# A change to a kernel

A Trainium2 kernel in Tile. Each change is traced through the code before it is run; then its result is given, and at the end why.

## The inputs

From the reference program:

~~~python
D_MODEL = 1024
BATCH = 1
SEQ = 256
DEPTH = 1
MEM_LEN = 256
SSD_HEADS = 16
SSD_HEAD_DIM = 64
SSD_INNER = SSD_HEADS * SSD_HEAD_DIM
SSD_GROUPS = 4
SSD_STATE = 128
SSD_CONV = 4
SSD_CHUNK = 128
SSD_XBC = SSD_INNER + 2 * SSD_GROUPS * SSD_STATE
ATT_HEADS = 16
ATT_HEAD_DIM = 64
ATT_WIDTH = ATT_HEADS * ATT_HEAD_DIM
KV_RANK = 256
IDX_HEADS = 16
IDX_DIM = 64
TOPK_MAX = 256
Q_BLOCK = 128
MEM_HEADS = 4
MEM_HEAD_DIM = D_MODEL // MEM_HEADS
D_FF = 2816
ALPHA = (2.0 * DEPTH) ** 0.25
BETA = (8.0 * DEPTH) ** -0.25
LN_EPS = 1e-5
RMS_EPS = 1e-6
IN_SPLITS = (D_MODEL, D_MODEL, SSD_INNER, SSD_XBC, SSD_HEADS,
             ATT_WIDTH, KV_RANK, IDX_HEADS * IDX_DIM, IDX_DIM, IDX_HEADS)
D_IN = 2 * D_MODEL + SSD_INNER + SSD_XBC + SSD_HEADS + ATT_WIDTH + KV_RANK + IDX_HEADS * IDX_DIM + IDX_DIM + IDX_HEADS
_first_inputs = first_inputs
_narrow_inputs = first_inputs
DEPTH_2 = 2
CHUNK = 64
N_A_LAYERS = DEPTH_2 // 2
N_B_LAYERS = DEPTH_2 - N_A_LAYERS
TOP_K = 2
def setup_inputs(seed=0):
    out = dict(first_inputs(seed))
    for name, value in second_inputs(seed + 1).items():
        if name != "x":
            out[name + "_2"] = value
    for name, value in third_inputs(seed + 2).items():
        if name != "x":
            out[name + "_3"] = value
    return out
def setup_inputs(seed=0):
    import zlib
    import numpy as np
    out = dict(_drawn_inputs(seed))
    spreads = {}
    factors = {'q_norm_a_3': 8.0,
     'k_norm_a_3': 8.0,
     'q_norm_b_3': 8.0,
     'k_norm_cmp_3': 8.0,
     'k_norm_sel_3': 8.0,
     'k_norm_win_3': 8.0,
     'cmp_pos_k_3': 8.0,
     'cmp_pos_v_3': 6.624}
    for name, (base, spread) in spreads.items():
        noise = np.random.default_rng([zlib.crc32(name.encode()), seed]).standard_normal(out[name].shape)
        drawn = base * np.exp(spread * noise) if base else spread * noise
        out[name] = jnp.asarray(drawn.astype(out[name].dtype))
    for name, factor in factors.items():
        out[name] = (out[name] * factor).astype(out[name].dtype)
    return out
~~~

## The kernel

This version passes the check below. Parts that the changes do not touch are left out, as marked.

~~~python
import math
from contextlib import ExitStack
from functools import partial
import numpy as np
import concourse.bass as bass
import concourse.tile as tile
from concourse import mybir
F32 = mybir.dt.float32
F32R = mybir.dt.float32r
I32 = mybir.dt.int32
U8 = mybir.dt.uint8
AF = mybir.ActivationFunctionType
OP = mybir.AluOpType
AX = mybir.AxisListType
PSUM = bass.MemoryType.PSUM
S = 256
D = 1024
NEG = -1e30
class K:
    def __init__(self, tc, ctx, inp):
        self.tc, self.nc, self.inp = tc, tc.nc, inp
        pool = lambda name, bufs, **kw: ctx.enter_context(tc.tile_pool(name=name, bufs=bufs, **kw))
        self.raw = pool("raw", 4)
        self.wh = pool("wh", 4)
        self.wl = pool("wl", 4)
        self.big = pool("big", 12)
        self.work = pool("work", 1)
        self.small = pool("small", 3)
        self.const = pool("const", 1)
        self.mm = pool("mm", 3, space=PSUM)
        self.ps = pool("ps", 5, space=PSUM)
# ... lines 32 to 38 stand in the diff
            t = self.const.tile(list(src.shape), F32, name="c_" + name)
            if queue is not None:
                queue.dma_start(t, src)
            else:
                self.load(t, src)
            self.consts[name] = t
        return self.consts[name]
    def u8(self, dtype=F32, name="u8"):
# ... lines 47 to 53 left out
    def w(self, kb, shape=None, dtype=F32, name="w"):
        t = self.work.tile([128, 256 * kb], dtype, name=name, tag=f"w{kb}", bufs={1: 7, 2: 4, 4: 5}[kb])
        if shape is None or len(shape) == 1:
            return t if shape is None else t[:, :shape[0]]
        names = "abcd"[:len(shape)]
        return t[:, :int(np.prod(shape))].rearrange(f"p ({' '.join(names)}) -> p {' '.join(names)}", **dict(zip(names, shape)))
    def bcast(self, src, n, name):
        t = self.w(1 if n <= 256 else 4, [n], F32, name)
        self.load(t, bass.AP(tensor=src.tensor, offset=src.offset, ap=[[0, 128], [1, n]]))
        return t
    def load(self, dst, src):
        if self.mark is None:
            self.nc.sync.dma_start(dst, src)
        else:
            with self.tc.issue_after(self.mark.ins):
                self.nc.sync.dma_start(dst, src)
    def split(self, H, L, src):
        self.nc.scalar.copy(H, src)
        self.nc.vector.tensor_tensor(L, src, H, op=OP.subtract)
# ... lines 73 to 78 stand in the diff
        for c0, m in segs:
            if callable(w):
                self.mark = w(rv[:, :, o:o + m], k0, g, c0, m)
            else:
# ... lines 83 to 97 stand in the diff
            f()
    def evacuate(self, todo):
        self.flush()
        self.pend = [f for f in [f() for f in todo] if callable(f)]
    @staticmethod
    def extent(blk):
        return (blk[0][0], sum(m for _, m in blk)) if isinstance(blk, list) else blk
    def linear(self, xs, w, cols, evac, tiles=2, rows=128):
        nc = self.nc
        kn = len(xs)
        for blk in cols:
            segs = blk if isinstance(blk, list) else [blk]
            n = sum(m for _, m in segs)
            sub = [(c, min(512, n - c)) for c in range(0, n, 512)]
            acc = [[self.mm.tile([128, 512], F32, name="mm") for _ in sub] for _ in range(tiles)]
            step = 8 if n <= 256 else min(4, 2048 // n)
            group = 8 if tiles == 2 else step
            starts = [0] + list(range(kn % group or group, kn, group))
            for k0, k1 in zip(starts, starts[1:] + [kn]):
                g = k1 - k0
                ws = []
                for j in range(0, g, step):
                    ws += self.weights(w, k0 + j, min(step, g - j), blk)
                for t in range(tiles):
                    for j in range(g):
                        h, l = (v[:, t, :rows] for v in xs[k0 + j])
                        first, last = k0 + j == 0, k0 + j == kn - 1
                        wh, wl = ws[j]
                        for i, (c, m) in enumerate(sub):
                            p = acc[t][i][:rows, :m]
                            nc.tensor.matmul(p, h, wh[:, c:c + m], start=first, stop=False)
                            nc.tensor.matmul(p, h, wl[:, c:c + m], start=False, stop=False)
                        for i, (c, m) in enumerate(sub):
                            nc.tensor.matmul(acc[t][i][:rows, :m], l, wh[:, c:c + m], start=False, stop=last)
            col = lambda i: segs[i][0] if len(segs) == len(sub) else segs[0][0] + sub[i][0]
            self.evacuate([partial(evac, t, col(i), sub[i][1], acc[t][i][:rows, :sub[i][1]]) for t in range(tiles) for i in range(len(sub))])
    def linear_t(self, xs, w, cols, evac, pairs=False):
        nc = self.nc
        kn = len(xs)
        for blk in cols:
            c0, n = self.extent(blk)
            m = n // 128
            acc = [self.mm.tile([128, 2, 256], F32, name="mm") for _ in range((m + 1) // 2)]
            for k0 in range(0, kn, 4):
                g = min(4, kn - k0)
                ws = self.weights(w, k0, g, blk)
                for i in range(m):
                    s = slice(i * 128, i * 128 + 128)
                    o = acc[i // 2][:, i % 2].rearrange("p (t n) -> p t n", t=2)
                    for j in range(g):
                        h, l = xs[k0 + j]
                        k = k0 + j
                        wh, wl = ws[j]
                        first = k == 0 and i % 2 == 0
                        nc.tensor.matmul(o, wh[:, s], h, start=first, stop=False, skip_group_check=True)
                        nc.tensor.matmul(o, wh[:, s], l, start=False, stop=False, skip_group_check=True)
                        nc.tensor.matmul(o, wl[:, s], h, start=False, stop=(k == kn - 1), skip_group_check=True)
            if pairs:
                self.evacuate([partial(evac, c0 + i * 256, acc[i]) for i in range(m // 2)])
            else:
                self.evacuate([partial(evac, c0 + i * 128, acc[i // 2][:, i % 2]) for i in range(m)])
# ... lines 159 to 161 left out
    def transpose_split(self, src, t, out, c0, n, pool=None):
        nc = self.nc
        ident = self.const_in("ident")
        for c in range(0, n, 4):
            m = min(4, n - c)
            p = (pool or self.ps).tile([128, 4, 128], F32, name="ps" if pool is None else "mm")
            for j in range(m):
                nc.tensor.transpose(p[:, j], src[:, (c + j) * 128:(c + j + 1) * 128], ident)
            a = c0 + c
            H, L = out
            self.split(H[:, t, a:a + m], L[:, t, a:a + m], p[:, :m])
    def split_tokens(self, x, n=8, pool=None):
        out = [(self.operand("xh"), self.operand("xl")) for _ in range((n + 7) // 8)]
        for t in range(2):
            for i, o in enumerate(out):
                m = min(8, n - 8 * i)
                self.transpose_split(x[:, t, i * 1024:i * 1024 + m * 128], t, o, 0, m, pool)
        return self.pairs(out, n)
# ... lines 180 to 182 left out
    def rstd(self, out, var, eps, scale=1.0):
        nc = self.nc
        r, n = var.shape
        v = self.small.tile([128, n], F32, name=f"var{n}")[:r]
        if scale == 1.0:
            nc.vector.tensor_scalar(v, var, eps, None, op0=OP.add)
        else:
            nc.vector.tensor_scalar(v, var, scale, eps, op0=OP.mult, op1=OP.add)
        nc.gpsimd.tensor_tensor(out, v, self.mhalf[:r].to_broadcast([r, n]) if n > 1 else self.mhalf[:r], op=OP.pow)
    def setup(self):
# ... lines 193 to 197 left out
        one = self.const.tile([128, 1], F32, name="ones")
        self.nc.gpsimd.memset(one, 1.0)
        self.ones = one.to_broadcast([128, 128])
        self.nc.scalar.copy(self.small.tile([128, 1], F32, name="first"), one)
# ... lines 202 to 206 left out
    def normalize(self, r, stats, eps, gb, out):
        nc = self.nc
        g, b = gb
        mv = self.small.tile([128, 2], F32, name="mv")
        nc.vector.bn_aggr(mv, stats)
        rs = self.small.tile([128, 1], F32, name="rs")
        self.rstd(rs, mv[:, 1:2], eps)
        for c in range(0, D, 512):
            o = slice(c, c + 512)
            nc.vector.scalar_tensor_tensor(r[:, o], r[:, o], mv[:, 0:1], g[:, o], op0=OP.subtract, op1=OP.mult)
            nc.vector.scalar_tensor_tensor(out[:, o], r[:, o], rs, b[:, o], op0=OP.mult, op1=OP.add)
# ... lines 218 to 229 left out
    def ffn(self, xs, w_in, w_out, hidden, make):
        nc = self.nc
        n = hidden // 128
        tiles = [(self.operand("hh"), self.operand("hl")) for _ in range((n + 7) // 8)]
        for c0 in range(0, hidden, 512):
            w = min(512, hidden - c0)
            sg = self.w(4, [2, 512], name="sg")
            def gate(t, c, m, p):
# ... lines 238 to 256 left out
    def silu(self, out, x, n, scale=None, half=0.5):
        nc = self.nc
        t = self.work.tile([128, 512], F32, name="tanh", bufs=2)[:, :n]
        nc.scalar.activation(t, x, AF.Tanh, scale=half)
# ... lines 261 to 267 left out
        nc.scalar.activation(out, x, AF.Tanh, scale=half)
# ... lines 269 to 288 left out
def attend64(k, t, q, key, addend, value, finish, more=None):
# ... lines 290 to 325 left out
def dsa(k, xs, sm, w_in, kv_norm_w, w_uk, w_uv):
# ... lines 327 to 347 left out
    for t in range(2):
        c = sm[:, t, 16:272]
        junk = k.w(1, name="junk")
        ss = k.small.tile([128, 1], F32, name="ss")
        nc.vector.scalar_tensor_tensor(junk, c, 1.0, c, op0=OP.mult, op1=OP.mult, accum_out=ss)
        rs = k.small.tile([128, 1], F32, name="rs")
        k.rstd(rs, ss, 1e-6, 1.0 / 256)
        nc.vector.scalar_tensor_tensor(c, c, rs, kvw, op0=OP.mult, op1=OP.mult)
# ... lines 356 to 379 left out
    later = k.const_in("spos")
# ... lines 381 to 445 left out
def ssd(k, sm, xc, sz, dt_bias, a_log, d_skip, norm_w):
    nc = k.nc
    ident, tri = k.const_in("ident"), k.const_in("tri")
    small = lambda name, shape=(2, 16): k.small.tile([128] + list(shape), F32, name=name, bufs=1)
    dtb, al, ds = small("dtb", (16,)), small("al", (16,)), small("ds", (16,))
    for t, src in ((dtb, dt_bias), (al, a_log), (ds, d_skip)):
        k.load(t, bass.AP(tensor=src.tensor, offset=src.offset, ap=[[0, 128], [1, 16]]))
    raw = small("raw")
# ... lines 454 to 532 left out
    nw = k.bcast(norm_w, D, "nw")
    for t in range(2):
        ss = k.small.tile([128, 4], F32, name="ss4")
        rs = k.small.tile([128, 4], F32, name="rs4")
        for g in range(4):
            o = slice(g * 256, g * 256 + 256)
            nc.vector.tensor_tensor(y[:, t, o], y[:, t, o], sz[:, t, o], op=OP.mult)
            junk = k.w(1, name="junk")
# ... lines 541 to 589 left out
        p = k.mm.tile([128, 2, 256], F32, name="mm")
# ... lines 591 to 609 left out
def hybrid_layer(k, x, a):
# ... lines 611 to 613 left out
    norm = lambda n: k.layer_norm_params(w(n + "_g"), w(n + "_b"))
# ... lines 615 to 618 left out
    xs = k.split_tokens(x1)
    w_in = w("w_in")
# ... lines 621 to 644 left out
    mv = k.tok("mv")
# ... lines 646 to 652 left out
    x3 = k.tok("x3")
    memory_xattn(k, k.split_tokens(x2), mkt, mv, w("w_mq"), w("w_mo"), k.residual_norm(x2, alpha, 1e-5, norm("ln3"), x3),
                 lambda: values(1536, 2048))
    x4 = k.tok("x4")
# ... lines 657 to 659 left out
def retention(k, xs, w_in, w_out, evac):
# ... lines 661 to 677 left out
    k.linear_t(xs, w_in, blocks(0, 1024), rotate(q), pairs=True)
    k.linear_t(xs, w_in, blocks(1024, 2048), rotate(kk), pairs=True)
# ... lines 680 to 689 left out
    def gated(t, c, n, g):
# ... lines 691 to 694 left out
        o = slice(h % 2 * 512, h % 2 * 512 + 512)
# ... lines 696 to 699 left out
        mv = k.small.tile([128, 2], F32, name="mv")
        rs = k.small.tile([128, 1], F32, name="rs")
        nc.vector.bn_stats(s, p)
        nc.vector.bn_aggr(mv, s)
        k.rstd(rs, mv[:, 1:2], 1e-5)
        y = k.w(2, [512], F32, "ry")
        nc.vector.tensor_scalar(y, p, mv[:, 0:1], rs, op0=OP.subtract, op1=OP.mult)
        nc.vector.tensor_tensor(y, y, sg, op=OP.mult)
        return lambda: k.transpose_split(y, t, ys[h // 2], h % 2 * 4, 4)
    k.linear(xs, w_in, blocks(4096, 6144), gated)
    k.flush()
    k.linear(k.pairs(ys, 16), w_out, blocks(0, 1024), evac)
def stick_breaking(k, xs, w_kv, w_q, w_out, evac):
    nc = k.nc
    rtri, sneg = (k.load_rows(k.inp["c_" + n], 1, n) for n in ("nrtri", "sneg"))
    spos = k.const_in("spos")
    kt, qt, v = k.act8(F32, "sk"), k.act8(F32, "sq"), k.tok("sv")
    values = lambda c0, c1: k.linear(xs, w_kv, blocks(c0, c1), lambda t, c, n, p: nc.scalar.copy(v[:, t, c - 1024:c - 1024 + n], p))
# ... lines 718 to 720 left out
    def evac_q(c, p):
        last[:] = [nc.scalar.activation(qt[:, c // 128], p, AF.Copy, scale=0.125)]
# ... lines 723 to 726 left out
    s0, s1 = slice(0, 128), slice(128, 256)
    es = [k.u8(F32, "sbe")[:, :4 * 384].rearrange("p (h n) -> p h n", n=384) for _ in range(4)]
    for h in range(16):
        o = slice(64 * (h % 2), 64 * (h % 2) + 64)
# ... lines 731 to 738 left out
        nc.scalar.activation(a, a, AF.Exp, scale=-1.0)
# ... lines 740 to 742 left out
        nc.vector.tensor_tensor(d, d, spos[:, None, :].to_broadcast([128, 2, 128]), op=OP.mult)
# ... lines 744 to 746 left out
        nc.vector.tensor_tensor(e[:, 128:384].rearrange("p (m n) -> p m n", m=2), p[:, 128:384].rearrange("p (m n) -> p m n", m=2),
                                sneg[:, None, :].to_broadcast([128, 2, 128]), op=OP.add)
# ... lines 749 to 751 left out
    for h0 in range(0, 16, 4):
        po = k.ps.tile([128, 2, 256], F32, name="ps")
        for h in range(h0, h0 + 4):
            o = slice(64 * (h % 2), 64 * (h % 2) + 64)
            e = es[h // 4][:, h % 4]
            po_h = po[o, (h - h0) // 2]
            hv = slice(h * 64, h * 64 + 64)
# ... lines 759 to 761 left out
        c = slice(h0 // 2, h0 // 2 + 2)
        k.split(ys[0][0][:, :, c], ys[0][1][:, :, c], po.rearrange("p c (t n) -> p t c n", t=2))
    k.linear(k.pairs(ys, 8), w_out, blocks(0, 1024), evac)
CAP = 96
CAPS = [96] * 5 + [64] * 3
PAIRS = [(0, 5), (1, 6), (2, 7), (3, 4)]
LEAD = 4
def expert(k, pool, xg, o, cap, w_in, w_out, hidden, evac, first=None, midway=None):
# ... lines 770 to 773 left out
    hs = [k.u8(F32, "eh")[:, :16 * cap].rearrange("p (c t) -> p c t", c=16) for _ in range(2)]
# ... lines 775 to 778 left out
    def accumulators():
        name = "mm" if pool is k.mm else "ps"
        return [pool.tile([128, 512], F32, name=name) for _ in range(groups)]
# ... lines 782 to 784 left out
        for c in range(m):
            nc.tensor.transpose(p[:, c], h[0:64, c * 128:c * 128 + 128], ident[0:64, 0:64])
        dst = hidden_units(c0 // 128, 2 * m)[:, :, g * 32:g * 32 + 32].rearrange("p (s c) t -> p c s t", s=2)
        nc.vector.tensor_copy(dst, p.rearrange("p c (s t) -> p c s t", s=2))
    pend = []
    def flush():
        for f in pend:
            f()
# ... lines 793 to 799 stand in the diff
    for c0 in starts:
        w = min(1024, hidden - c0)
        sub = w // 2
        acc = accumulators()
        per = 1024 // w
        for c in range(0, 8, per):
            raw = piece().rearrange("p (k g n) -> p k g n", k=per, g=2)
            for i in range(per):
                src = w_in[(c + i) * 128:(c + i) * 128 + 128].rearrange("p (g n) -> p g n", g=2)[:, :, c0:c0 + w]
                k.mark = nc.sync.dma_start(raw[:, i], src)
            for g in range(groups):
                for i in range(per):
                    for j in range(4):
                        nc.tensor.matmul(acc[g][32 * j:32 * j + 32, :sub], xg[:, c + i, o + 32 * g:o + 32 * g + 32],
                                         raw[:, i, j // 2, j % 2 * sub:j % 2 * sub + sub], start=(c + i == 0), stop=(c + i == 7),
                                         tile_position=(0, 32 * j), skip_group_check=True)
            if c + per == 2:
                flush()
            if c + per == 8:
                for g in range(groups):
                    h = k.wl.tile([128, 1024], F32, name="wl")[:, :512]
                    nc.scalar.activation(h[64:128, :sub], acc[g][0:64, :sub], AF.Silu)
                    nc.vector.tensor_tensor(h[0:64, :sub], h[64:128, :sub], acc[g][64:128, :sub], op=OP.mult)
                    pend.append(partial(turn, g, h, c0, sub))
# ... lines 824 to 827 left out
    for i in range(0, n, 2):
        raw = piece().rearrange("p (g n) -> p g n", g=2)
        k.mark = nc.sync.dma_start(raw, w_out[i * 128:i * 128 + 256].rearrange("(g p) n -> p g n", p=128))
        for g in range(groups):
            for j in range(4):
                c = i + j // 2
                nc.tensor.matmul(acc[g][32 * j:32 * j + 32], hidden_units(c)[:, 0, 32 * g:32 * g + 32],
                                 raw[:, j // 2, j % 2 * 512:j % 2 * 512 + 512], start=(i == 0), stop=(i == n - 2),
# ... lines 836 to 843 left out
def moe(k, x, xs, w_router, w_in, w_out, y, before_rest):
# ... lines 845 to 847 left out
    iota = k.load_rows(k.inp["c_iota"], 1, "iota")
    low = k.load_rows(k.inp["c_low"], 1, "low")
    hidden = w_out.shape[1]
    small = lambda name, shape=(2, 8), dtype=F32: k.small.tile([128] + list(shape), dtype, name=name, bufs=1)
    wr = k.w(1, [8, 8], F32, "wr")
    k.load(wr, w_router.rearrange("(c p) e -> p c e", p=128))
    wrh, wrl = k.w(1, [8, 8], F32R, "wrh"), k.w(1, [8, 8], F32R, "wrl")
    k.split(wrh, wrl, wr)
# ... lines 856 to 869 left out
    sel, gate = small("sel"), small("gate")
    a, b = k.w(1, [2, 8, 8], F32, "cmp"), k.w(1, [2, 8, 8], F32, "cmp")
    others = lg[:, :, None, :].to_broadcast([128, 2, 8, 8])
    own = lg[:, :, :, None].to_broadcast([128, 2, 8, 8])
    nc.vector.tensor_tensor(a, others, own, op=OP.is_gt)
    nc.vector.tensor_tensor(b, others, own, op=OP.is_equal)
    nc.vector.tensor_tensor(b, b, low.rearrange("p (a b) -> p a b", a=8)[:, None].to_broadcast([128, 2, 8, 8]), op=OP.mult)
# ... lines 877 to 881 left out
    nc.vector.tensor_tensor(gate, lg, mx[:, :, None].to_broadcast([128, 2, 8]), op=OP.subtract)
    nc.scalar.activation(gate, gate, AF.Exp)
    nc.vector.tensor_tensor(gate, gate, sel, op=OP.mult)
    nc.vector.tensor_reduce(ss, gate, axis=AX.X, op=OP.add)
    nc.vector.reciprocal(ss, ss)
    nc.vector.tensor_tensor(gate, gate, ss[:, :, None].to_broadcast([128, 2, 8]), op=OP.mult)
# ... lines 888 to 891 left out
    slot = small("slot")
    nc.vector.scalar_tensor_tensor(slot, sel, -1e4, p[:, 0:16].rearrange("p (t e) -> p t e", t=2), op0=OP.mult, op1=OP.add)
    nc.vector.tensor_scalar(slot, slot, 9999.0, None, op0=OP.add)
# ... lines 895 to 898 left out
    rows = lambda v: v[:, :, None].to_broadcast([128, 8, 8])
    cols = lambda v: v[:, None, :].to_broadcast([128, 8, 8])
# ... lines 901 to 905 left out
    nc.vector.tensor_tensor(a[:, 0], cols(length), rows(length), op=OP.is_gt)
    nc.vector.tensor_tensor(b[:, 0], cols(length), rows(length), op=OP.is_equal)
# ... lines 908 to 910 left out
    at = k.w(1, [8, 8], F32, "at")
    nc.vector.tensor_tensor(at, cols(rank), rows(eight), op=OP.is_equal)
    def ordered(name, v):
        a, out = square(), small(name)
        for t in range(2):
            nc.vector.tensor_tensor(a[:, t], at, cols(v[:, t]), op=OP.mult)
        nc.vector.tensor_reduce(out, a, axis=AX.X, op=OP.add)
        return out
    slots, gates = ordered("slots", slot), ordered("gates", gate)
    a = square()
    nc.vector.tensor_tensor(a[:, 0], at, cols(eight), op=OP.mult)
    number = small("number", (8,), I32)
    with nc.allow_low_precision("small whole numbers"):
        nc.vector.tensor_reduce(number, a[:, 0], axis=AX.X, op=OP.add)
    caps, beyond, over = small("caps", (8,)), small("beyond", (8,)), small("over", (1,))
    for i, cap in enumerate(CAPS):
        if i == 0:
            nc.vector.tensor_scalar(caps, at[:, 0], float(cap), None, op0=OP.mult)
        else:
# ... lines 930 to 938 stand in the diff
    for t in range(2):
        k.split(xt[0][:, t], xt[1][:, t], x[:, t])
    def pick(P, o, cap, col, off):
        for t in range(2):
            nc.vector.tensor_scalar(P[:, t, o:o + cap], iota[:, off:off + cap], col(t), None, op0=OP.is_equal)
    def gather(P, n):
        xg = k.u8(F32, "xg")[:, :8 * n].rearrange("p (c n) -> p c n", c=8)
        for c in range(0, 8, 2):
            p = k.ps.tile([128, 2, 256], F32, name="ps")
            for j in range(2):
                for i in range(2):
                    for t in range(2):
                        nc.tensor.matmul(p[:, j, :n], xt[i][:, t, (c + j) * 128:(c + j) * 128 + 128], P[:, t, :n],
                                         start=(i + j + t == 0), stop=(i + t == 2), skip_group_check=True)
            nc.scalar.copy(xg[:, c:c + 2], p[:, :, :n])
        return xg
    def back(P, o, cap):
        pt = k.w(1, [2, 128], F32R, "pback")
        p = k.ps.tile([128, 2, 128], F32, name="ps")
        for t in range(2):
            nc.tensor.transpose(p[:cap, t], P[:, t, o:o + cap].bitcast(F32), ident)
        nc.any.tensor_copy(pt[:cap], p[:cap])
        return pt
    def dense(P, w):
        def first(h):
            sg = k.w(4, [2, 512], F32, "sg")
            parts = [k.w(4, [2, 512], F32R, n) for n in ("dh", "dl")]
            def gate(t, c, m, p):
                nc.scalar.activation(sg[:, t], p, AF.Silu)
            def up(t, c, m, p):
                nc.vector.tensor_tensor(sg[:, t], sg[:, t], p, op=OP.mult)
                k.split(parts[0][:, t], parts[1][:, t], sg[:, t])
            k.linear(xs, w, [(0, 512)], gate)
            k.linear(xs, w, [(hidden, 512)], up)
            p = k.ps.tile([128, 4, CAP], F32, name="ps")
            for c in range(4):
                for i in range(2):
                    for t in range(2):
                        nc.tensor.matmul(p[:, c], parts[i][:, t, c * 128:c * 128 + 128], P[:, t, 0:CAP],
                                         start=(c + i + t == 0), stop=(i + t == 2), skip_group_check=True)
            nc.scalar.copy(h[:, 0:4], p)
        return first
    stats = small("mstats", (2, 2, 6))
    def run(pool, xg, o, cap, wi, wo, pt, g, last, first=None, midway=None):
        made = []
        def evac(i, p):
            if not made:
                made.append(k.w(4, [2, 512], F32, "res"))
            res = made[0]
            odd = k.wh.tile([128, 1024], F32, name="wh")[:, :512]
            nc.scalar.copy(odd[:64], p[64:128])
            for c in range(2):
                nc.vector.tensor_tensor(res[32 * i:32 * i + 32, c], odd[32 * c:32 * c + 32], p[32 * c:32 * c + 32], op=OP.add)
        yield from expert(k, pool, xg, o, cap, wi, wo, hidden, evac, first, midway)
        f = [v.tile([128, 1024], F32R, name=m).rearrange("p (c n) -> p c n", c=2) for v, m in ((k.wh, "wh"), (k.wl, "wl"))]
        k.split(f[0][:cap], f[1][:cap], made[0][:cap])
        for c in range(2):
            for t in range(2):
                q = k.ps.tile([128, 512], F32, name="ps")
                for i in range(2):
                    nc.tensor.matmul(q, pt[:cap, t], f[i][:cap, c], start=(i == 0), stop=(i == 1))
                o = slice(c * 512, c * 512 + 512)
                nc.vector.scalar_tensor_tensor(y[:, t, o], q, g(t), y[:, t, o], op0=OP.mult, op1=OP.add)
                if last:
                    nc.vector.bn_stats(stats[:, t, c], y[:, t, o])
    def pair(two):
        P = k.w(2, [2, sum(CAPS[r] for r in two)], F32R, "P")
        o = 0
        pts = []
        for r in two:
            pick(P, o, CAPS[r], lambda t: slots[:, t, r:r + 1], 0)
            pts.append(back(P, o, CAPS[r]))
            o += CAPS[r]
        return P, gather(P, o), pts
    def numbered(r):
        with tc.issue_after(k.mark.ins):
            e = nc.values_load(number[0:1, r:r + 1], engines=[mybir.EngineType.SP], min_val=0, max_val=7)
# ... lines 1016 to 1023 stand in the diff
        for i, r in enumerate(two):
# ... lines 1025 to 1052 stand in the diff
    nc = k.nc
    w = lambda n: a[n + "_2"]
    alpha = 4.0 ** 0.25
    norm = lambda n, i: k.layer_norm_params(w(n + "_g")[i], w(n + "_b")[i])
    x1 = k.tok("x1")
    retention(k, k.split_tokens(x), w("ret_w_in")[0], w("ret_w_out")[0], k.residual_norm(x, alpha, 1e-5, norm("ln_mix", 0), x1))
    x2 = k.tok("x2")
    k.ffn(k.split_tokens(x1), w("ffn_w_in")[0], w("ffn_w_out")[0], 2816,
          lambda: k.residual_norm(x1, alpha, 1e-5, norm("ln_ffn", 0), x2))
    x3 = k.tok("x3")
    stick_breaking(k, k.split_tokens(x2), w("sb_w_kv"), w("sb_w_q")[0], w("sb_w_out")[0],
                   k.residual_norm(x2, alpha, 1e-5, norm("ln_mix", 1), x3))
    y = k.tok("moe_y")
# ... lines 1066 to 1079 stand in the diff
    tab = k.small.tile([33, 16], F32, name="rel", bufs=1)
    nc.gpsimd.memset(tab, 1.0)
    k.load(tab[:32], rel_bias)
    hot = k.w(2, [384], F32, "hot")
    k.load(hot[:33], k.inp["c_buckets"])
    p = k.ps.tile([128, 512], F32, name="ps")
    nc.tensor.matmul(p[:16, :384], tab, hot[:33], start=True, stop=True)
    row = k.w(2, [384], F32, "brow")
    nc.vector.tensor_copy(row[:16], p[:16, :384])
    dram = nc.dram_tensor("bias_rows", [128, 16, 384], F32, kind="Internal").ap()
    nc.scalar.dma_start(dram.rearrange("p h n -> h p n"), row[:16, None, :].to_broadcast([16, 128, 384]))
    return dram
def windows(k, kv2, pc):
# ... lines 1093 to 1097 left out
    parts = k.w(4, [2, 16, 32], F32R, "wins")
    k.split(parts[:, 0], parts[:, 1], win.rearrange("p m g c -> p m (g c)"))
    return [(parts[:, 0, m:m + 1], parts[:, 1, m:m + 1]) for m in range(16)]
def compress(k, xs, w1, w2):
    nc = k.nc
    hid = k.w(1, name="hid")
    k.linear(xs, w1, [(0, 256)], lambda t, c, n, p: nc.scalar.activation(hid[:32], p, AF.Gelu_apprx_tanh), tiles=1, rows=32)
# ... lines 1105 to 1112 left out
def third_params(k, a):
    nc = k.nc
    w = lambda n: a[n + "_3"][0]
    gr = k.w(1, [2, 64], F32, "gr")
    for i, n in enumerate(("q_norm_a", "k_norm_a", "q_norm_b", "k_norm_sel", "k_norm_win")):
        k.load(gr[i:i + 1], bass.AP(tensor=w(n).tensor, offset=w(n).offset, ap=[[0, 1], [0, 2], [1, 64]]))
    p = k.ps.tile([128, 512], F32, name="ps")
    nc.tensor.transpose(p[:, :5], gr[:5].rearrange("p a b -> p (a b)"), k.const_in("ident")[:5, :5])
    gains = k.small.tile([128, 5], F32, name="gains", bufs=1)
    nc.vector.tensor_copy(gains, p[:, :5])
    for i in (0, 2):
        nc.vector.tensor_scalar(gains[:, i:i + 1], gains[:, i:i + 1], 0.125, None, op0=OP.mult)
    pos = []
    for n in ("cmp_pos_k", "cmp_pos_v"):
        pr = k.w(1, [128], F32, "pr")
        k.load(pr[:16], w(n).rearrange("(m l) d -> m (l d)", l=2))
        p = k.ps.tile([128, 512], F32, name="ps")
        nc.tensor.transpose(p[:, :16], pr[:16], k.const_in("ident")[:16, :16])
# ... lines 1131 to 1144 stand in the diff
    return each, (k.pairs([parts], 8),) + tuple([v[:, t:t + 1] for t in range(2)] for v in (rs, half))
def third_block(k, x, a, rows, params, entry, out):
    nc = k.nc
    w = lambda n: a[n + "_3"][0]
    ident = k.const_in("ident")
    w_in = w("w_in")
    gains, pos = params
    xs, rms, hrms = entry
    def inv_norm(t, p, n):
        sq = k.w(2, [n, 64], F32, "sq")
        nc.scalar.activation(sq, p.rearrange("p (h d) -> p h d", d=64), AF.Square, scale=rms[t])
        ss, rs = k.small.tile([128, n], F32, name=f"hss{n}"), k.small.tile([128, n], F32, name=f"hrs{n}")
        nc.vector.tensor_reduce(ss, sq, axis=AX.X, op=OP.add)
        k.rstd(rs, ss, 1e-6, 1.0 / 64)
        return rs
    def to_features(n, dst, t, gain):
# ... lines 1161 to 1164 left out
        nc.scalar.activation(dst[:, :, t * 128:t * 128 + 128], p[:, :m], AF.Copy, scale=gain)
    def normed(dst, gain):
        def evac(t, c, m, p):
            n = k.w(2, [512], F32, "hn")
            nc.scalar.activation(n, p, AF.Copy, scale=rms[t])
            rs = inv_norm(t, p, 8)
            def rest():
                v = n.rearrange("p (h d) -> p h d", d=64)
                nc.vector.tensor_tensor(v, v, rs[:, :, None].to_broadcast([128, 8, 64]), op=OP.mult)
# ... lines 1174 to 1179 left out
    gb = k.small.tile([128, 2, 24], F32, name="gb", bufs=1)
    def twice(t, p, o, dst, gain=None):
        rs = inv_norm(t, p[:, o:o + 128], 2) if gain is not None else None
        n = k.w(1, [2, 2, 64], F32, "tw")
        nc.vector.tensor_scalar(n, p[:, o:o + 128].rearrange("p (g d) -> p g d", g=2)[:, :, None, :].to_broadcast([128, 2, 2, 64]),
                                rms[t], None, op0=OP.mult)
        def features():
            for g in range(2):
                nc.vector.tensor_scalar(n[:, g], n[:, g], rs[:, g:g + 1], None, op0=OP.mult)
# ... lines 1189 to 1198 left out
        return both if gain is None else features
    def mixed(t, c, n, p):
        if c == 2560:
            todo = [twice(t, p, i * 128, kv2[:, i]) for i in range(2)] + [twice(t, p, 256, qkb[:, 4:6], gains[:, 3:4])]
            nc.scalar.activation(vt[:, t, 512:640], p[:, 384:512], AF.Copy, scale=rms[t])
            return lambda: [f() for f in todo]
        else:
            todo = twice(t, p, 0, qkb[:, 6:8], gains[:, 4:5])
# ... lines 1207 to 1213 stand in the diff
    bias = [k.act8(F32, f"bias{j}") for j in range(2)]
    for j in range(2):
        k.load(bias[j], bass.AP(tensor=rows.tensor, offset=rows.offset + 127 + 8 * 384 * j, ap=[[16 * 384 - 1, 128], [384, 8], [1, 256]]))
    ht, w2 = compress(k, wins[0], w("cmp_w1_k"), w("cmp_w2_k"))
    p = k.ps.tile([128, 512], F32, name="ps")
    for c in range(2):
        nc.tensor.matmul(p[:32, :64], ht[:, c], w2[:, c], start=(c == 0), stop=(c == 1))
    gc = k.w(1, [64], F32, "gc")
    k.load(gc, bass.AP(tensor=w("k_norm_cmp").tensor, offset=w("k_norm_cmp").offset, ap=[[0, 128], [1, 64]]))
    kn = k.w(1, [2, 64], F32, "kn")
    ss, rs = k.small.tile([128, 1], F32, name="ss"), k.small.tile([128, 1], F32, name="rs")
    nc.vector.tensor_copy(kn[:32, 0], p[:32, :64])
    nc.vector.scalar_tensor_tensor(kn[:32, 1], kn[:32, 0], 1.0, kn[:32, 0], op0=OP.mult, op1=OP.mult, accum_out=ss[:32])
    k.rstd(rs[:32], ss[:32], 1e-6, 1.0 / 64)
    for j in (1, 0):
        nc.vector.scalar_tensor_tensor(kn[:32, j], kn[:32, 0], rs[:32], gc[:32], op0=OP.mult, op1=OP.mult)
    p = k.ps.tile([128, 512], F32, name="ps")
    nc.tensor.transpose(p[:, :32], kn[:32].rearrange("p a b -> p (a b)"), ident[:32, :32])
    kct = k.small.tile([128, 2, 16], F32, name="kct", bufs=1)
    nc.vector.tensor_copy(kct.rearrange("p a b -> p (a b)"), p[:, :32])
    k.linear(xs, w_in, [(0, 512)], normed(qka[:, 0:4], gains[:, 0:1]))
    k.linear(xs, w_in, [(512, 512)], normed(qka[:, 4:8], gains[:, 1:2]))
    zs = k.tok("zs")
    k.linear(xs, w_in, [(1536, 512)], lambda t, c, n, p: k.silu(zs[:, t, 0:512], p, 512, rms[t], hrms[t]))
# ... lines 1238 to 1248 left out
    k.sigmoid(gb, gb)
    y = k.tok("y")
    k.claim(nc, y)
    valid = k.load_rows(k.inp["c_cvalid"], 1, "cvalid")
    for t in range(2):
        ts = slice(t * 128, t * 128 + 128)
        yb = y[:, t, 512:1024].rearrange("p (h d) -> p h d", h=8)
        gate = gb[:, t].rearrange("p (h c) -> p h c", c=3)
        pp = [k.ps.tile([128, 4, 16], F32, name="ps") for _ in range(2)]
        for h_ in range(8):
            o = slice(64 * (h_ % 2), 64 * (h_ % 2) + 64)
# ... lines 1260 to 1262 left out
        ok = valid[:, t * 32:t * 32 + 15][:, None, :].to_broadcast([128, 8, 15])
        no = valid[:, t * 32 + 16:t * 32 + 31][:, None, :].to_broadcast([128, 4, 15])
# ... lines 1265 to 1269 left out
        nc.vector.tensor_tensor(sc, sc, mx[:, :, None].to_broadcast([128, 8, 15]), op=OP.subtract)
# ... lines 1271 to 1274 left out
        nc.vector.tensor_tensor(sums, sums, gate[:, :, 0], op=OP.mult)
# ... lines 1276 to 1284 left out
        nc.vector.tensor_tensor(yb, p.rearrange("p g (h d) -> p (g h) d", d=64), sums[:, :, None].to_broadcast([128, 8, 64]), op=OP.mult)
    for t in range(2):
# ... lines 1287 to 1289 left out
        gate = gb[:, t].rearrange("p (h c) -> p h c", c=3)
        add = lambda j: lambda h: bias[j][:, h, 256 - ns:]
        def finish_a(po, ri):
            nc.vector.tensor_tensor(ya, po, ri[:, :, None].to_broadcast([128, 8, 64]), op=OP.mult)
        def finish_b(c):
            def finish(po, ri):
                nc.vector.tensor_tensor(ri, ri, gate[:, :, c], op=OP.mult)
                u = k.w(2, [8, 64], F32, "ob")
                nc.vector.tensor_tensor(u, po, ri[:, :, None].to_broadcast([128, 8, 64]), op=OP.mult)
                nc.vector.tensor_tensor(yb, yb, u, op=OP.add)
            return finish
        half = lambda h_: slice(64 * (h_ % 2), 64 * (h_ % 2) + 64)
# ... lines 1302 to 1305 left out
    k.linear(xs, w_in, [(3352, 512)], lambda t, c, n, p: k.silu(zs[:, t, 512:1024], p, 512, rms[t], hrms[t]))
    gm = [k.tok("gm") for _ in range(2)]
    k.linear(xs, w_in, blocks(3864, 5912), lambda t, c, n, p: k.sigmoid(gm[(c - 3864) // 1024][:, t, (c - 3864) % 1024:(c - 3864) % 1024 + n], p, hrms[t]))
    for t in range(2):
        nc.vector.tensor_tensor(y[:, t], y[:, t], zs[:, t], op=OP.mult)
    ys = k.split_tokens(y)
# ... lines 1312 to 1315 left out
    k.linear(ys[:4], w("w_branch_a"), blocks(0, 1024), gated(gm[0]))
# ... lines 1317 to 1359 left out
def build(tc, a, out):
    with ExitStack() as ctx:
# ... lines 1362 to 1368 left out
        x, params, entry = second_block(k, x, a)
# ... lines 1370 to 1382 left out
~~~

## The check

Each version is built for the chip and then run in the instruction-level simulator with its race detector on. The run must end, and the outputs must be finite and agree with the reference within bounds. A version can fail by a data race, a semaphore race, a deadlock, NaN or inf, wrong values, a read of memory that it has not written, or a refusal by the build. The simulator fills memory that was never written with NaN and refuses most reads of bytes that still belong to an earlier tile. Tile gives a tile its slot at its first write; tiles of one tag take their slots in the order in which the code first writes them, while other ready work may be reordered; a deadlock over slots is found when the kernel is built.

## Change 1, to the kernel above

~~~diff
--- before.py
+++ after.py
@@ -32,7 +32,8 @@
         self.consts = {}
         self.mark = None
         self.pend = []
-        self.pieces = 0
+        self.pieces, self.rooms = 0, 4
+        self.ready = {}
     def const_in(self, name, queue=None):
         if name not in self.consts:
             src = self.inp["c_" + name]
@@ -73,6 +74,24 @@
     def weights(self, w, k0, g, cols):
         segs = cols if isinstance(cols, list) else [cols]
         n = sum(m for _, m in segs)
+        raw = self.ready.pop((k0, str(cols)), None)
+        if raw is None:
+            raw = self.fetch(w, k0, g, cols)
+        out = []
+        per = 4 if n <= 256 else 2 if n <= 512 else 1
+        for j in range(0, g, per):
+            m = min(per, g - j)
+            H = self.wh.tile([128, 1024], F32R, name="wh")
+            L = self.wl.tile([128, 1024], F32R, name="wl")
+            self.split(H[:, :m * n], L[:, :m * n], raw[:, j * n:(j + m) * n])
+            out += [(H[:, i * n:(i + 1) * n], L[:, i * n:(i + 1) * n]) for i in range(m)]
+        return out
+    def ahead(self, w, cols):
+        for k0 in range(0, 8, 4):
+            self.ready[k0, str(cols)] = self.fetch(w, k0, 4, cols)
+    def fetch(self, w, k0, g, cols):
+        segs = cols if isinstance(cols, list) else [cols]
+        n = sum(m for _, m in segs)
         raw = self.raw.tile([128, 2048], F32, name="wr")
         rv = raw[:, :g * n].rearrange("p (g n) -> p g n", g=g)
         o = 0
@@ -83,15 +102,7 @@
                 src = w[k0 * 128:(k0 + g) * 128, c0:c0 + m].rearrange("(g p) n -> p g n", p=128)
                 self.mark = self.nc.sync.dma_start(rv[:, :, o:o + m], src)
             o += m
-        out = []
-        per = 4 if n <= 256 else 2 if n <= 512 else 1
-        for j in range(0, g, per):
-            m = min(per, g - j)
-            H = self.wh.tile([128, 1024], F32R, name="wh")
-            L = self.wl.tile([128, 1024], F32R, name="wl")
-            self.split(H[:, :m * n], L[:, :m * n], raw[:, j * n:(j + m) * n])
-            out += [(H[:, i * n:(i + 1) * n], L[:, i * n:(i + 1) * n]) for i in range(m)]
-        return out
+        return raw
     def flush(self):
         todo, self.pend = self.pend, []
         for f in todo:
@@ -793,7 +804,7 @@
         pend.clear()
     def piece():
         k.pieces += 1
-        if k.pieces % 7 < 4:
+        if k.pieces % 7 < k.rooms:
             return k.raw.tile([128, 2048], F32, name="wr")
         return k.u8(F32, "wr")
     starts = list(range(512 if first else 0, hidden, 1024))
@@ -930,9 +941,8 @@
             nc.vector.scalar_tensor_tensor(caps, at[:, i], float(cap), caps, op0=OP.mult, op1=OP.add)
     nc.vector.tensor_tensor(beyond, cnt, caps, op=OP.subtract)
     nc.vector.tensor_reduce(over, beyond, axis=AX.X, op=OP.max)
-    more = small("more", (2,), I32)
-    for i in range(2):
-        nc.vector.tensor_scalar(more[:, i:i + 1], over, CAP * i + 0.5, 8.0, op0=OP.is_gt, op1=OP.mult)
+    more = small("more", (1,), I32)
+    nc.vector.tensor_scalar(more, over, 0.5, 8.0, op0=OP.is_gt, op1=OP.mult)
     late = small("late")
     nc.vector.tensor_tensor(late, slot, caps[:, None, :].to_broadcast([128, 2, 8]), op=OP.subtract)
     xt = [k.u8(F32R, n).rearrange("p (t d) -> p t d", t=2) for n in ("xth", "xtl")]
@@ -1016,8 +1026,12 @@
         return [w[bass.ds(e, 1)].rearrange("e d h -> (e d) h") for w in (w_in, w_out)]
     made = [pair(PAIRS[0])]
     weights = [(w_in[0], w_out[0])]
+    loops = []
     def prepare(n):
-        made.append(pair(PAIRS[n]))
+        if n < 4:
+            made.append(pair(PAIRS[n]))
+        else:
+            loops.append(nc.values_load(more[0:1, 0:1], min_val=0, max_val=8))
     for n, two in enumerate(PAIRS):
         P, xg, pts = made[n]
         going = []
@@ -1025,28 +1039,29 @@
             wi, wo = (w_in[0], w_out[0]) if r == 0 else numbered(r)
             going.append(run((k.mm, k.ps)[i], xg, CAPS[two[0]] * i, CAPS[r], wi, wo, pts[i],
                              partial(lambda r, t: gates[:, t, r:r + 1], r), r == PAIRS[-1][1],
-                             dense(P, wi) if r == 0 else None, partial(prepare, n + 1) if i and n < 3 else None))
+                             dense(P, wi) if r == 0 else None, partial(prepare, n + 1) if i else None))
             for _ in range(0 if i else LEAD):
                 next(going[0])
         done = object()
         while going:
             going = [g for g in reversed(going) if next(g, done) is not done][::-1]
     before_rest()
-    for r in range(2):
-        k.mark = None
-        n = nc.values_load(more[0:1, r:r + 1], min_val=0, max_val=8)
-        with tc.For_i(0, n, 1) as e:
-            one = k.small.tile([128, 8], F32, name="one")
-            nc.sync.dma_start(one, k.inp["c_ident"][bass.ds(e, 1), 0:8].to_broadcast([128, 8]))
-            col, junk = k.small.tile([128, 2, 2], F32, name="ecol"), k.small.tile([128, 8], F32, name="ejunk")
-            for t in range(2):
-                for i, m in enumerate((late, gate)):
-                    nc.vector.scalar_tensor_tensor(junk, m[:, t], 1.0, one, op0=OP.mult, op1=OP.mult, accum_out=col[:, t, i:i + 1])
+    k.mark = None
+    k.rooms = 0
+    with tc.For_i(0, loops[0], 1) as e:
+        one = k.small.tile([128, 8], F32, name="one")
+        nc.sync.dma_start(one, k.inp["c_ident"][bass.ds(e, 1), 0:8].to_broadcast([128, 8]))
+        col, junk = k.small.tile([128, 2, 2], F32, name="ecol"), k.small.tile([128, 8], F32, name="ejunk")
+        for t in range(2):
+            for i, m in enumerate((late, gate)):
+                nc.vector.scalar_tensor_tensor(junk, m[:, t], 1.0, one, op0=OP.mult, op1=OP.mult, accum_out=col[:, t, i:i + 1])
+        wi, wo = (w[bass.ds(e, 1)].rearrange("e d h -> (e d) h") for w in (w_in, w_out))
+        for r in range(2):
             P = k.w(2, [2, 2 * CAP], F32R, "P")
             pick(P, 0, CAP, lambda t: col[:, t, 0:1], CAP * r)
-            for _ in run(k.mm, gather(P, CAP), 0, CAP, w_in[bass.ds(e, 1)].rearrange("e d h -> (e d) h"), w_out[bass.ds(e, 1)].rearrange("e d h -> (e d) h"),
-                back(P, 0, CAP), lambda t: col[:, t, 1:2], True):
+            for _ in run(k.mm, gather(P, CAP), 0, CAP, wi, wo, back(P, 0, CAP), lambda t: col[:, t, 1:2], True):
                 pass
+    k.rooms = 4
     k.mark = None
     return stats
 def second_block(k, x, a):
@@ -1066,14 +1081,24 @@
     for t in range(2):
         nc.scalar.mul(y[:, t], x3[:, t], alpha)
     later = []
-    stats = moe(k, x3, k.split_tokens(x3), w("moe_w_router")[0], w("moe_w_in")[0], w("moe_w_out")[0], y,
-        lambda: later.extend((norm("ln_ffn", 1), third_params(k, a))))
-    gb, (nw, *params) = later
+    def before_rest():
+        g, b = norm("ln_ffn", 1)
+        nw, *params = third_params(k, a)
+        gw, bw = nw, k.w(4, name="bw")
+        nc.gpsimd.tensor_tensor(bw, b, nw, op=OP.mult)
+        nc.gpsimd.tensor_tensor(gw, g, nw, op=OP.mult)
+        k.ahead(a["w_in_3"][0], THIRD_FIRST)
+        later.extend(((g, b), (gw, bw), params))
+    stats = moe(k, x3, k.split_tokens(x3), w("moe_w_router")[0], w("moe_w_in")[0], w("moe_w_out")[0], y, before_rest)
+    gb, gw, params = later
     x4 = k.tok("x4")
-    each, entry = third_entry(k, x4, nw)
+    each, entry = third_entry(k, x4)
     for t in range(2):
-        k.normalize(y[:, t], stats[:, t], 1e-5, gb, x4[:, t])
-        each(t)
+        mv = k.small.tile([128, 2], F32, name="mv")
+        nc.vector.bn_aggr(mv, stats[:, t])
+        rs = k.small.tile([128, 1], F32, name="rs")
+        k.rstd(rs, mv[:, 1:2], 1e-5)
+        each(t, y[:, t], mv[:, 0:1], rs, gw, gb)
     return x4, params, entry
 def bias_rows(k, rel_bias):
     nc = k.nc
@@ -1131,14 +1156,20 @@
         pos.append(k.small.tile([128, 16], F32, name=n, bufs=1))
         nc.vector.tensor_copy(pos[-1], p[:, :16])
     return k.bcast(w("norm_w"), D, "nw"), gains, pos
-def third_entry(k, x, nw):
+THIRD_FIRST = (2560, 512)
+def third_entry(k, x):
     nc = k.nc
     h = k.tok("h")
     parts = (k.operand("xh"), k.operand("xl"))
     ss, rs, half = (k.small.tile([128, 2], F32, name=n, bufs=1) for n in ("xss", "xrs", "xhalf"))
-    def each(t):
-        nc.vector.tensor_tensor(h[:, t], x[:, t], nw, op=OP.mult)
-        k.transpose_split(h[:, t], t, parts, 0, 8)
+    def each(t, y, mean, scale, gw, gb):
+        for (g, b), out in ((gw, h[:, t]), (gb, x[:, t])):
+            for c in range(0, D, 512):
+                o = slice(c, c + 512)
+                nc.vector.scalar_tensor_tensor(out[:, o], y[:, o], mean, g[:, o], op0=OP.subtract, op1=OP.mult)
+                nc.vector.scalar_tensor_tensor(out[:, o], out[:, o], scale, b[:, o], op0=OP.mult, op1=OP.add)
+            if g is gw[0]:
+                k.transpose_split(h[:, t], t, parts, 0, 8)
         nc.scalar.activation(h[:, t], x[:, t], AF.Square, accum_out=ss[:, t:t + 1])
         k.rstd(rs[:, t:t + 1], ss[:, t:t + 1], 1e-6, 1.0 / D)
         nc.gpsimd.tensor_scalar(half[:, t:t + 1], rs[:, t:t + 1], 0.5, None, op0=OP.mult)
@@ -1207,7 +1238,7 @@
             nc.scalar.activation(vt[:, t, 640:768], p[:, 128:256], AF.Copy, scale=rms[t])
             nc.vector.tensor_scalar(gb[:, t], p[:, 256:280], rms[t], None, op0=OP.mult)
             return todo
-    k.linear(xs, w_in, [(2560, 512), (3072, 280)], mixed)
+    k.linear(xs, w_in, [THIRD_FIRST, (3072, 280)], mixed)
     k.linear(xs, w_in, [(2048, 512)], normed(qkb[:, 0:4], gains[:, 2:3]))
     wins = [windows(k, kv2[:, i], pos[i]) for i in range(2)]
     k.linear(xs, w_in, [(1024, 512)], lambda t, c, n, p: nc.scalar.activation(vt[:, t, 0:512], p, AF.Copy, scale=rms[t]))
~~~

### Trace

1. The hunks, in order.
- `__init__`: adds `self.rooms = 4` and `self.ready = {}`.
- `weights` is split into `fetch` plus the split loop; `ahead` holds two `raw` tiles (tag `wr`, 4 slots) in `ready`.
- The old tail of `weights` becomes `return raw`.
- `piece`: the `raw`/`u8` choice now uses `k.rooms`.
- `more` shrinks to one I32 column.
- `prepare(4)` loads the loop count.
- The two `For_i` loops become one with a static `r` loop inside, `rooms = 0`.
- `before_rest` adds `bw` (tag `w4`, 5 slots), overwrites `nw` as `gw`, and calls `ahead`.
- `third_entry.each` forms `h` and `x4` directly from `y`.
- `third_block` uses `THIRD_FIRST`.

2. Does the prefetch key match its consumer? `ahead` stores `(0, "(2560, 512)")` and `(4, "(2560, 512)")`, each with `g=4`. In `linear`, `blk=(2560,512)`, `n=512`, `step=min(4,4)=4`, `group=8`, `kn=8`, `starts=[0]` since `range(8,8,8)` is empty. So `weights` is called with `k0=0,g=4` and `k0=4,g=4`. Both keys pop. Each tile holds 4×512=2048 floats, the tile's width. With `per=2`, the splits read `raw[:, 0:1024]` and `raw[:, 1024:2048]`, all written by the DMA. The source `a["w_in_3"][0]` equals `w("w_in")` in `third_block`.

3. Can another caller pop those keys, as the key omits `w`? Between `ahead` and `third_block` come the loop body (`expert` with `first=None`, which loads through `piece()`) and `each`. Neither printed path calls `weights`. The earlier uses, such as the `ffn` blocks near 2560, come before `ahead`, when `ready` is empty and `fetch` runs.

4. Slots of `wr` across the loop. The two prefetched tiles live from before `For_i` until `third_block`. With `k.rooms = 0`, `k.pieces % 7 < 0` never holds, so every piece in the body is `k.u8(F32, "wr")`. The body takes no `raw` slot, and the held tiles block nothing there. After the loop, `(3072, 280)` has `step=min(4,7)=4` and fetches two tiles, with two slots free.

5. Slots of `big` (12) in the body. The body of `u8` is left out. Live from outside are `y` and `xt` (two); the earlier `tok` tiles are read in the loop only as far as printed lines show, which is not at all. One `run` needs `xg`, two `hs` and at least one piece: about 7 of 12. The second `r` allocates `xg` after the first `xg`'s last read in code order. Each piece is read by matmuls that depend only on earlier tiles, so pieces recycle. After the loop `x4`, `h` and two operand tiles join `y`, fewer than 12.

6. Slots of `w4` (5). The body of `layer_norm_params` is left out; `bcast` with `n=1024` takes `w(4)`, so `g`, `b` take at most two of these. Add `nw` (also `gw`) and the new `bw`: four held across the loop. Inside, `res = k.w(4, [2,512])` is the fifth, which fills the tag exactly. For `r=1` the new `res` is first written in `evac`, and the old one is last read by `k.split(f[0][:cap], f[1][:cap], made[0][:cap])`, which precedes it in code and needs only `wh`/`wl` slots. The slot frees, so no cycle forms. Is an older `w4` tile still live? `sg` and `parts` of `dense` are last read in pair 0, and each `res` of the main pairs ends at its split. Of `expert`, lines 824–827 and 836–843 are left out. `third_block` allocates `w4` only after `each` has finished with all four.

7. The two GpSimd products. `bw = b*nw` reads `nw`, then `gw = g*nw` writes over `nw`. The read comes first in code, and Tile tracks that write-after-read on the tile. All operands are SBUF fp32 `[128,1024]`, starting at partition 0; the Trainium skill's "GPSIMD Engine Reference" bars only PSUM for this engine and has each core work its own 16 partitions. `k.w(4, name="bw")` with `shape=None` returns the whole tile, fully written.

8. Values of the fused normalisation. The old form was `x4 = ((y-mean)*g)*rs + b`, then `h = x4*nw`. The new first pass gives `((y-mean)*gw)*rs + bw = ((y-mean)*g*rs + b)*nw`, the same up to fp32 rounding. The second pass gives `x4`. Since `out` is now the scratch, `y` stays intact for the second pass. `g is gw[0]` holds only in the first pass, because the pair `gw` holds the `nw` object and `gb[0]` is another. `Square` overwrites `h[:, t]` after the transposes read it, an ordinary tracked dependency. `mv` and `rs` have 3 slots for two allocations. The inner `rs` in `third_entry` is named `xrs`, a separate tag.

9. `more` and the loop count. `over > 0.5` times 8 gives 0 or 8, the old column 0. `prepare(4)` is passed as `midway` for `n=3, i=1`. Is `loops[0]` filled before use? The line in `expert` that calls `midway` is left out; `CAPS[4]=96` matches the cap of `r=3`, and `made[n]` for earlier `n` shows `midway` fires for the `i=1` expert. `more` is written by the vector op well before. The value now lives from mid-pair 3 to the loop. The Trainium skill does not say how such a register is held; between the two points only one SP `numbered` load comes earlier in pair 3, and none later.

10. Values of the merged loop. For expert `e`, `late = slot - caps`. Trip `r=0` picks `iota[0:96]`, trip `r=1` picks `iota[96:192]`. The largest overflow is at most 256-64=192, so both windows cover it. Where overflow is at most 96, `r=1` has an all-zero `P`, `xg` is zero, Silu(0)·0 is 0, and `pt` is zero, so `y` gains 0, finite. `col` is written once per trip before both reads. `bn_stats` is rewritten after each update of `y`, the last one at `r=1`. With zero trips, `stats` comes from `r == PAIRS[-1][1]`, unchanged. For `e=7` the slices `ds(7,1)` stay within 8 experts.

11. `k.mark`. `fetch` sets it to the last prefetch DMA, and the next line after `before_rest()` resets it to `None`, so no `issue_after` edge crosses into the loop. `k.rooms = 4` is restored afterwards.

12. Space. No new pool tags appear; `more` shrinks, and `bw` uses an existing tag. PSUM use per `run` is unchanged and sequential.

13. Weighing. No printed line leads to a fault. The riskiest points are the exactly full `w4` tag inside the loop, closed by the split that reads `made[0]` before the next `res` is written, and the two `raw` tiles held over the loop, closed by `k.rooms = 0`. A slot deadlock from omitted code remains the likeliest way to fail. The forecast is a pass.

Verdict before the run: it passes the check (chance of passing: 72 in 100).

### Result

The version deadlocked.

~~~text
DeadlockException: Deadlock detected!
Tile res_18398 (needed by I-17570, BassTileLoopBlock from kernel.py::1051) is waiting for a slot of tag 'w4' of pool 'work' (bufs=5); only 4 of that tag's slots are held (by bw_17563, ln_b_17535, ln_g_17533, nw_17561), but this control-flow block can't start until as many are free as its body uses.
Tile wr_19582 (needed by I-19583, InstDMACopy from kernel.py::103) is waiting for a slot of tag 'wr' (without tag= or offset=, a tile's tag is its name) of pool 'raw' (bufs=4); all of that tag's slots are held by wr_17566, wr_17568, wr_19456, wr_19466.
If the tiles on a line above must be live at the same time, raise bufs= for their tag or give some of them another tag.
  line 1410, in kernel: with tile.TileContext(nc) as tc:
~~~

## Trying a fix

The message's first line says that the `For_i` block cannot start: `bw`, `ln_b`, `ln_g` and `nw` hold 4 of the 5 `w4` slots, and the body needs more than the one left. The merged body runs `run` twice, and each evaluates `made.append(k.w(4, [2, 512], F32, "res"))`, so it has two `res` tiles. The block reserves its slots before it starts, so step 6's recycling between trips does not help: 4 + 2 exceeds 5. The merge, together with the added `bw`, set it off. The `wr` line is likely a consequence: the prefetched tiles' readers wait behind the loop. A repair must let the body need one `w4` slot. Sharing one `res` keeps the merge and early products, and costs no space.

~~~diff
--- before.py
+++ after.py
@@ -990,6 +990,6 @@
         return first
     stats = small("mstats", (2, 2, 6))
-    def run(pool, xg, o, cap, wi, wo, pt, g, last, first=None, midway=None):
-        made = []
+    def run(pool, xg, o, cap, wi, wo, pt, g, last, first=None, midway=None, made=None):
+        made = made or []
         def evac(i, p):
             if not made:
@@ -1057,8 +1057,9 @@
                 nc.vector.scalar_tensor_tensor(junk, m[:, t], 1.0, one, op0=OP.mult, op1=OP.mult, accum_out=col[:, t, i:i + 1])
         wi, wo = (w[bass.ds(e, 1)].rearrange("e d h -> (e d) h") for w in (w_in, w_out))
+        res = k.w(4, [2, 512], F32, "res")
         for r in range(2):
             P = k.w(2, [2, 2 * CAP], F32R, "P")
             pick(P, 0, CAP, lambda t: col[:, t, 0:1], CAP * r)
-            for _ in run(k.mm, gather(P, CAP), 0, CAP, wi, wo, back(P, 0, CAP), lambda t: col[:, t, 1:2], True):
+            for _ in run(k.mm, gather(P, CAP), 0, CAP, wi, wo, back(P, 0, CAP), lambda t: col[:, t, 1:2], True, made=[res]):
                 pass
     k.rooms = 4
~~~

The body now has one `w4` tile, and 4 + 1 fills the five slots. The second trip's `evac` overwrites `res` only after the first trip's `k.split` has read it, an order that Tile tracks; all 96 rows are rewritten. Pairs outside the loop still get their own tile. No space is added. The remaining risk is a `w4` tile in a left-out line, or a shortage in `big`, now that every piece goes there. A pass is likely. Chance of passing: 80 in 100.

The patched version passed the check.

The pass confirms that the block asked for two `w4` slots, and that the `wr` line was a consequence. It cures the fault for the check and keeps the merged loop and the early products; it was not run on a chip. It gives up a separate `res` per trip, so the second trip's `evac` waits for the first trip's `k.split`. "all 96 rows are rewritten" rests on left-out calls of `evac`. "A repair must let the body need one `w4` slot" is too strong: with three tiles held across the loop, or with a sixth slot, two `res` tiles would have had room as well.

## Why change 1 failed

The deciding rule comes from the message: a control-flow block starts only when as many slots of a tag are free as its body uses. The holders cannot give way, because `each` reads them after the loop. Before the change, each loop had one `run` and `before_rest` made no `bw`: three `w4` slots held, two free, one needed. The failure is in Tile's slot allocation at build.

On a chip. The build stops while the instructions are being ordered, so no program exists and nothing reaches a chip.

The trace in hindsight. Step 6 reached the right tag and counted the four held tiles correctly, then closed the suspicion wrongly: "The slot frees, so no cycle forms." It let the second `res` take the first one's slot, as in straight-line code. The printed code gave the count: `for r in range(2):` puts two `res` allocations in one body, against 5 − 4 = 1 free slot.

Steps 5 and 12 relied on reuse for `big` and PSUM. The patched version still runs `run` twice in the body and passes, so those tags do not run short. Each `run` with its `gather` and `back` makes at least nine `ps` tiles for five slots, so slots are reused inside a body; what failed is the step from there to a need of one slot for the two `res` tiles. Step 13 named the full `w4` tag as a risk and repeated the false closure.

Step 9 also miscounts: in the pair `(3, 4)` both experts call `numbered`, so two such loads, not one, precede `prepare(4)`. This slip has no part in the deadlock.

To carry over. When a change puts more work into one `tc.For_i` body or keeps more tiles live across it, compare for each tag the slots left free by the tiles held from outside with the slots that the body uses. A body may make more tiles of a tag than the tag has slots, as it does with `ps`, but its use can be more than the tiles that must be live at once. Do not assume that one free slot serves two successive tiles of the body, since the build wants the block's slots free before it starts.
